# A change to a kernel

A Trainium2 kernel in raw Bass for eight cores. Each change is traced through the code before it is run; then its result is given, and at the end why.

## The inputs

From the reference program:

~~~python
D_MODEL = 1024
BATCH = 8
SEQ = 2048
DEPTH = 1
DEC_BATCH = 128
DEC_SEQ = 4
CONV_DIM = D_MODEL
CONV_WIDTH = 31
SSM_EXPAND = 2
SSM_DIM = SSM_EXPAND * D_MODEL
SSM_HEAD_DIM = 64
SSM_HEADS = SSM_DIM // SSM_HEAD_DIM
SSM_GROUPS = 8
SSM_STATE = 128
SSM_CONV_WIDTH = 4
SSM_CHUNK = 128
SSM_XBC = SSM_DIM + 2 * SSM_GROUPS * SSM_STATE
IN_SIZES = (CONV_DIM, CONV_DIM, CONV_DIM, SSM_DIM, SSM_XBC, SSM_HEADS, D_MODEL, D_MODEL)
IN_PROJ_DIM = 3 * CONV_DIM + SSM_DIM + SSM_XBC + SSM_HEADS + 2 * D_MODEL
EPS = 1e-6
def setup_inputs(seed: int = 0) -> dict:
    key = jax.random.key(seed)
    ks = jax.random.split(key, 26)
    f32 = jnp.float32
    def nrm(k, shape, s):
        return jax.random.normal(k, shape, f32) * s
    dt0 = jnp.exp(jax.random.uniform(ks[19], (DEPTH, SSM_HEADS), f32,
                                     minval=math.log(1e-3), maxval=math.log(1e-1)))
    return {
        'x_prompt': nrm(ks[0], (BATCH, SEQ, D_MODEL), 1.0),
        'x_sample': nrm(ks[1], (DEC_BATCH, DEC_SEQ, D_MODEL), 1.0),
        'c_prompt': nrm(ks[2], (BATCH, D_MODEL), 1.0),
        'c_sample': nrm(ks[3], (DEC_BATCH, D_MODEL), 1.0),
        'state_conf_conv': nrm(ks[4], (DEPTH, DEC_BATCH, CONV_WIDTH - 1, CONV_DIM), 1.0),
        'state_ssm_conv': nrm(ks[5], (DEPTH, DEC_BATCH, SSM_CONV_WIDTH - 1, SSM_XBC), 1.0),
        'state_ssm': nrm(ks[6], (DEPTH, DEC_BATCH, SSM_HEADS, SSM_HEAD_DIM, SSM_STATE), 0.1),
        'w_ada': nrm(ks[7], (DEPTH, D_MODEL, 3 * D_MODEL), 0.1 * D_MODEL ** -0.5),
        'b_ada': nrm(ks[8], (DEPTH, 3 * D_MODEL), 0.01),
        'g_pre': 1.0 + nrm(ks[9], (DEPTH, D_MODEL), 0.01),
        'g_post': 1.0 + nrm(ks[10], (DEPTH, D_MODEL), 0.01),
        'w_in': nrm(ks[11], (DEPTH, D_MODEL, IN_PROJ_DIM), D_MODEL ** -0.5),
        'conf_dw_w': nrm(ks[12], (DEPTH, CONV_WIDTH, CONV_DIM), CONV_WIDTH ** -0.5),
        'conf_dw_b': nrm(ks[13], (DEPTH, CONV_DIM), 0.01),
        'conf_ln_g': 1.0 + nrm(ks[14], (DEPTH, CONV_DIM), 0.01),
        'conf_ln_b': nrm(ks[15], (DEPTH, CONV_DIM), 0.01),
        'w_conf_out': nrm(ks[16], (DEPTH, CONV_DIM, D_MODEL), CONV_DIM ** -0.5),
        'ssm_dw_w': nrm(ks[17], (DEPTH, SSM_CONV_WIDTH, SSM_XBC), SSM_CONV_WIDTH ** -0.5),
        'ssm_dw_b': nrm(ks[18], (DEPTH, SSM_XBC), 0.01),
        'ssm_dt_bias': dt0 + jnp.log(-jnp.expm1(-dt0)),
        'ssm_a_log': jnp.log(jax.random.uniform(ks[20], (DEPTH, SSM_HEADS), f32, minval=1.0, maxval=16.0)),
        'ssm_d': 1.0 + nrm(ks[21], (DEPTH, SSM_HEADS), 0.01),
        'ssm_norm_g': 1.0 + nrm(ks[22], (DEPTH, SSM_DIM), 0.01),
        'w_ssm_out': nrm(ks[23], (DEPTH, SSM_DIM, D_MODEL), SSM_DIM ** -0.5),
        'w_o': nrm(ks[24], (DEPTH, D_MODEL, D_MODEL), D_MODEL ** -0.5),
    }
~~~

## The kernel

This version passes the check below. Parts that the changes do not touch are left out, as marked.

~~~python
import contextlib
import numpy as np
import concourse.bass as bass
import concourse.mybir as mybir
from concourse.bass_utils import run_bass_kernel_spmd
F32 = mybir.dt.float32
BF16 = mybir.dt.bfloat16
AF = mybir.ActivationFunctionType
ALU = mybir.AluOpType
D = 1024
NCORE = 8
SEQ = 2048
NT = SEQ + 64
# ... lines 14 to 17 left out
PC_CDW, PC_SDW, PC_GPRE, PC_GPOST, PC_BADA, PC_CDWB, PC_LNG, PC_LNB, PC_SDWB, PC_NG = (
# ... lines 19 to 24 left out
    def up(self, *key):
        self.n += self.step
        self.at[key] = self.n
        return self.sem, self.step
# ... lines 29 to 39 left out
def v3(ap, a):
    return ap.rearrange("p (a b) -> p a b", a=a)
def s16(ap):
    return ap.rearrange("p (a b) -> p a b", a=16)
# ... lines 44 to 47 left out
def blk(k):
    return slice(512 * k, 512 * k + 512) if k < NB else slice(SEQ, NT)
# ... lines 50 to 53 left out
def build_pass(known):
# ... lines 55 to 57 left out
    def tally(name, step=1):
        t = Tally(stack.enter_context(nc.semaphore(name)), step, None if known is None else known[name])
# ... lines 60 to 63 left out
    def din(name, shape):
        return nc.dram_tensor(name, list(shape), F32, kind="ExternalInput").ap()
    def dout(name, shape):
        return nc.dram_tensor(name, list(shape), F32, kind="ExternalOutput").ap()
    xp = din("xp", [SEQ, D])
    xs_in = din("xs", [64, D])
    kf = din("kf", [128, K_N])
    kb = din("kb", [128, 1280])
    w_dt = din("w_dt", [128, 8, 32])
    w_ada = din("w_ada", [12, 128, 8, 256])
    w_wc = din("w_wc", [8, 128, 3072])
    w_wg = din("w_wg", [8, 128, 6144])
    w_c1 = din("w_c1", [8, 128, 2048])
    w_c2 = din("w_c2", [8, 128, 3072])
    w_wo = din("w_wo", [2, 128, 4096])
    st_conf = din("st_conf", [16, 30, D])
    st_cT = din("st_cT", [8, 128, 16, 30])
    st_xT = din("st_xT", [8, 128, 192])
    st_h = din("st_h", [16, 2048, 128])
    st_hT = din("st_hT", [8, 4, 128, 1024])
# ... lines 84 to 92 left out
    def sb(name, shape, dtype, place):
        n = 1
        for d_ in shape[1:]:
            n *= d_
        off = (place[0] + 31) // 32 * 32
        place[0] = off + n * (4 if dtype == F32 else 2)
        assert place[0] <= 229344, (name, place[0])
        return nc.alloc_sbuf_tensor_at(name, list(shape), dtype, offset=off)[:]
    ps = [stack.enter_context(nc.psum_tensor("ps%d" % i, [128, 512], F32))[:] for i in range(8)]
    def psb(i):
        return ps[i].bitcast(BF16)
# ... lines 104 to 111 stand in the diff
    wdt = sb("wdt", [128, 8, 32], BF16, r0)
    epsb = sb("epsb", [128, 1], F32, r0)
    ssx = sb("ssx", [128, 3, 4], F32, r0)
    ssd = sb("ssd", [128, 4, 5], F32, r0)
    dts = sb("dts", [64, 6, 32], F32, r0)
    xtail = sb("xtail", [128, 8, 4, 3], F32, r0)
    yn_s = sb("yn_s", [128, 16, 64], BF16, r0)
    hT = sb("hT", [128, 8, NT], BF16, r0)
    v = sb("v", [128, 8, NT], BF16, r0)
    v0 = r0[0] - 8 * NT * 2
# ... lines 122 to 135 stand in the diff
    pa1 = [x0 + NT * 4]
# ... lines 137 to 146 stand in the diff
    a_up = pa[0]
    upad = [sb("upad%d" % i, [128, 30 + SEQ], BF16, pa) for i in range(2)]
    ups = [sb("ups%d" % i, [128, 16, 34], BF16, pa) for i in range(2)]
# ... lines 150 to 154 left out
    pb = [x0]
# ... lines 156 to 158 left out
    Dg = sb("Dg", [128, 4, 4, 128], BF16, pb)
    xdt = [sb("xdt%d" % i, [128, 4, 256], BF16, pb) for i in range(2)]
# ... lines 161 to 168 stand in the diff
    ytok = [sb("ytok%d" % i, [128, 4, 256], BF16, pb) for i in range(2)]
    HTbf = [sb("HTbf%d" % i, [128, 256], BF16, pb) for i in range(2)]
# ... lines 171 to 216 left out
    pe_done, act_done, dve_done, pool_done = tally("pe_done"), tally("act_done"), tally("dve_done"), tally("pool_done")
# ... lines 218 to 273 left out
    def bch(t, u, c, width):
        g, s = divmod(u, 4)
        return t[:, 4 * s + c, 4 * g:4 * g + 4].unsqueeze(2).broadcast_to([128, 4, width])
# ... lines 277 to 282 left out
    with nc.Block() as block:
        @block.tensor
        def _(e):
            SET = ((0, 1, 2), (5, 6, 7))
# ... lines 287 to 297 left out
            def pro(k):
                if k < NB:
# ... lines 300 to 305 left out
                    for q in range(4):
                        bank = (SET[k % 2] + (3 + k % 2,))[q]
# ... lines 308 to 318 left out
            def proj(m):
# ... lines 320 to 327 left out
                if m == 5:
                    e.wait_ge(*act_done["dend"])
                    e.wait_ge(*act_done["dend_s"])
# ... lines 331 to 336 left out
            def taps(m):
# ... lines 338 to 344 left out
                bank = ps[3 + m % 2]
                for tap in range(31):
                    if k < NB:
                        ins = e.matmul(bank, lhsT=Dc[cc % 2][:, tap, :], rhs=upad[cc % 2][:, 512 * k + tap:512 * k + tap + 512],
                                       start=(tap == 0), stop=(tap == 30))
                    else:
                        ins = e.matmul(s16(bank[:, 0:64]), lhsT=Dc[cc % 2][:, tap, :], rhs=ups[cc % 2][:, :, tap:tap + 4],
# ... lines 352 to 357 left out
            for m in range(40):
                if m + 1 < 5:
                    pro(m + 1)
                if m == 4:
# ... lines 362 to 367 left out
                                     start=(kc == 0), stop=(kc == 7))
                    for kc in range(8):
# ... lines 370 to 379 stand in the diff
                    proj(m + 1)
                if m != 4:
                    taps(m)
            for k in range(5):
                for cc in range(8):
# ... lines 385 to 387 left out
                    e.matmul(ps[5][:, 0:wid(k)], lhsT=onesb, rhs=ysq[cc % 2][:, 0, 0:wid(k)], start=(cc == 0), stop=(cc == 7))
                    e.matmul(ps[6][:, 0:wid(k)], lhsT=onesb, rhs=ysq[cc % 2][:, 1, 0:wid(k)], start=(cc == 0),
                             stop=(cc == 7)).then_inc(*pe_done.up("stat", k, cc))
            def item(k, u, j):
                g, s = divmod(u, 4)
                w = v3(wtile("wg", g), 8)
# ... lines 394 to 396 left out
                bank = ps[pp_bank(k, u, j)]
# ... lines 398 to 403 left out
                else:
                    c0_ = 128 * j + (512 if k == "z" else 0)
                    for kc in range(8):
                        ins = e.matmul(bank, lhsT=w[:, kc, c0_:c0_ + 128], rhs=hT[:, kc, blk(s)], start=(kc == 0), stop=(kc == 7))
                ins.then_inc(*pe_done.up(k, u, j))
            def btok(u):
# ... lines 410 to 412 left out
                for c in range(4):
                    ins = e.transpose(psb(4)[:, c * 128:(c + 1) * 128], xact[u % 2][:, 2, c * 128:(c + 1) * 128], identb)
# ... lines 415 to 421 left out
            def xtok(u):
                e.wait_ge(*dve_done["cbm", u])
                for c in range(4):
                    for j in range(2):
# ... lines 426 to 438 stand in the diff
                if n:
                    e.wait_ge(*dve_done["ytok", n - 1])
                for h in range(4):
                    e.matmul(ps[7][:, h * 64:(h + 1) * 64], lhsT=MT[c % 2][:, h, :], rhs=xdt[u % 2][:, c, h * 64:(h + 1) * 64],
# ... lines 443 to 451 left out
            def epi(u, part):
                if part == 0:
                    e.wait_ge(*pp_free("pyt", u, 0))
                    e.wait_ge(*dve_done["ytok", 4 * u + 3])
                    bank = v3(psb(pp_bank("pyt", u, 0)), 2)
                    for j in range(2):
                        for c in range(4):
                            ins = e.transpose(bank[:, j, c * 128:(c + 1) * 128], ytok[u % 2][:, c, j * 128:(j + 1) * 128], identb)
# ... lines 460 to 593 left out
        def _(e):
            SET = ((0, 1, 2), (5, 6, 7))
            e.wait_ge(*kf_in["kf"])
            e.activation(out=scT, in_=scT, func=AF.Silu).then_inc(*act_done.up("scT"))
            e.activation(out=a_bc, in_=a_bc, func=AF.Exp).then_inc(*act_done.up("a_bc"))
            e.wait_ge(*pool_done["ones"])
            def rms(k, np_):
                w = 4 if k < NB else 1
                e.wait_ge(*dve_done["ss", k])
                e.activation(out=ssx[0:np_, 1, 0:w], in_=ssx[0:np_, 0, 0:w], func=AF.Ln, bias=epsb[0:np_, :], scale=1.0 / D).then_inc(
                    *act_done.up("ln", k))
                e.wait_ge(*act_done["ln", k])
                e.activation(out=ssx[0:np_, 2, 0:w], in_=ssx[0:np_, 1, 0:w], func=AF.Exp, scale=-0.5).then_inc(*act_done.up("rs", k))
            def pro(k):
# ... lines 608 to 612 left out
                for q in range(4):
                    bank = (SET[k % 2] + (3 + k % 2,))[q]
                    e.wait_ge(*pe_done["xt", k, q])
                    for kc in (2 * q, 2 * q + 1):
                        ins = e.activation(out=hT[:, kc, blk(k)], in_=psb(bank)[:, (kc % 2) * 512:(kc % 2) * 512 + 512], func=AF.Identity,
                                           bias=modT[:, kc, 0:1], scale=G_all[:, kc, 0:1])
                ins.then_inc(*act_done.up("hT", k))
            def gates(m):
                cc, k = divmod(m, 5)
# ... lines 622 to 627 left out
            def conv_out(m):
                cc, k = divmod(m, 5)
                e.wait_ge(*pe_done["taps", m])
                e.activation(out=ycv[:, cc, blk(k)], in_=ps[3 + m % 2][:, 0:wid(k)], func=AF.Identity,
                             bias=prm[:, PC_CDWB + cc:PC_CDWB + cc + 1],
                             scale=0.5 if k < NB else 1.0).then_inc(*act_done.up("ycv", m))
            pro(0)
            gates(0)
            for m in range(40):
                if m + 1 < 5:
# ... lines 638 to 647 stand in the diff
                    e.activation(out=ecv, in_=v3(ps[5], 16), func=AF.Exp)
                    e.activation(out=cdv, in_=v3(ps[7], 16), func=AF.Exp)
                    e.activation(out=e_s, in_=ps[6][0:64, 32:64], func=AF.Exp).then_inc(*act_done.up("ec"))
                    e.wait_ge(*dve_done["dendd"])
                    e.activation(out=dendv, in_=dendv, func=AF.Exp).then_inc(*act_done.up("dend"))
                    e.activation(out=dend_s, in_=dend_s, func=AF.Exp).then_inc(*act_done.up("dend_s"))
# ... lines 654 to 666 left out
            def root(k):
                e.wait_ge(*dve_done["var", k])
                e.activation(out=mst[:, 1, 0:wid(k)], in_=mst[:, 1, 0:wid(k)], func=AF.Ln, bias=epsb).then_inc(*act_done.up("lnv", k))
                e.wait_ge(*act_done["lnv", k])
                e.activation(out=mst[:, 1, 0:wid(k)], in_=mst[:, 1, 0:wid(k)], func=AF.Exp, scale=-0.5).then_inc(*act_done.up("rstdv", k))
# ... lines 672 to 683 left out
            def item(k, u, j):
                g, s = divmod(u, 4)
                bank = ps[pp_bank(k, u, j)]
                e.wait_ge(*pe_done[k, u, j])
                if k == "p":
                    if s == 3:
                        e.activation(out=xtail[:, g, j, :], in_=bank[:, 509:512], func=AF.Copy)
                    if u >= 1:
                        e.wait_ge(*pool_done["hin", u - 1])
                    e.activation(out=xpad[u % 2][:, j, 3:515], in_=bank, func=AF.Copy).then_inc(*act_done.up("ev", "p", u, j))
                elif k == "c":
                    if u >= 2 and j < 2:
                        e.wait_ge(*dve_done["t1", u - 2])
                    col = PC_SDWB + CH(g, j)
                    e.activation(out=xact[u % 2][:, j, :], in_=bank, func=AF.Silu, bias=prm[:, col:col + 1]).then_inc(
                        *act_done.up("ev", "c", u, j))
                else:
                    if u >= 2:
                        e.wait_ge(*pool_done["yg", u - 2])
                    e.activation(out=zs[u % 2][:, j, :], in_=bank, func=AF.Silu).then_inc(*act_done.up("ev", "z", u, j))
            def decay(u, c):
                n = 4 * u + c
# ... lines 706 to 712 stand in the diff
                    e.wait_ge(*pe_done["py", n - 2])
                if u % 4 == 0 and c == 0:
# ... lines 715 to 718 left out
            def epi(u, part):
# ... lines 720 to 726 left out
                else:
# ... lines 728 to 730 left out
                    e.activation(out=rstd, in_=ps[pp_bank("pms", u, 0)], func=AF.Ln, bias=epsb, scale=1.0 / 256.0).then_inc(
                        *act_done.up("ev", "pms", u, 0))
                    e.wait_ge(*act_done["ev", "pms", u, 0])
                    e.activation(out=rstd, in_=rstd, func=AF.Exp, scale=-0.5).then_inc(*act_done.up("rstd", u))
            def step(g, k, i):
# ... lines 736 to 743 left out
                elif k == "c":
# ... lines 745 to 748 left out
                    for j in range(4):
                        col = PC_SDWB + CH(g, j)
                        ins = e.activation(out=xact_s[:, j, :], in_=ps[2][:, 64 * j:64 * j + 64], func=AF.Silu, bias=prm[:, col:col + 1])
                    ins.then_inc(*act_done.up("xact_s", g))
                elif k == "b2":
# ... lines 754 to 757 left out
                    e.activation(out=E_s.rearrange("p a b -> p (a b)"), in_=ps[2][0:64, 0:256], func=AF.Exp).then_inc(*act_done.up("E_s", g))
                    e.activation(out=cdc, in_=ps[2][:, 256:288], func=AF.Exp).then_inc(*act_done.up("cdc", g))
# ... lines 760 to 764 left out
                elif k == "ms":
# ... lines 766 to 768 left out
                    e.activation(out=rs_s, in_=ps[2][:, 0:64], func=AF.Ln, bias=epsb, scale=1.0 / 256.0).then_inc(*act_done.up("rsl", g))
                    e.wait_ge(*act_done["rsl", g])
                    e.activation(out=rs_s, in_=rs_s, func=AF.Exp, scale=-0.5).then_inc(*act_done.up("rs_s", g))
            for n in range(-1, 33):
                for s in range(8):
# ... lines 774 to 791 left out
                    if n + 1 < 32 and s == 5:
                        e.wait_ge(*pe_done["ptb", n + 1])
                        e.activation(out=Btok[(n + 1) % 2], in_=v3(psb(4)[:, 0:512], 4), func=AF.Copy).then_inc(*act_done.up("Btok", n + 1))
# ... lines 795 to 812 left out
            for i in range(17):
# ... lines 814 to 825 left out
                e.activation(out=ssd[0:np_, i % 4, 3:4], in_=ssd[0:np_, i % 4, 2:3], func=AF.Ln, bias=epsb[0:np_, :], scale=1.0 / D).then_inc(
                    *act_done.up("oln", i))
                e.wait_ge(*act_done["oln", i])
                e.activation(out=ssd[0:np_, i % 4, 4:5], in_=ssd[0:np_, i % 4, 3:4], func=AF.Exp, scale=-0.5).then_inc(*act_done.up("ors", i))
        @block.vector
        def _(e):
            SET = ((0, 1, 2), (5, 6, 7))
# ... lines 833 to 836 left out
            def pro(k):
# ... lines 838 to 850 left out
                else:
# ... lines 852 to 858 left out
                    e.tensor_tensor(out=g4(st4), in0=psb(0)[:, 0:512].rearrange("p (a b c) -> p a b c", a=8, b=16),
                                    in1=G_all[:, :, 1:17].unsqueeze(3).broadcast_to([128, 8, 16, 4]), op=ALU.mult).then_inc(*dve_done.up("st4"))
                    e.wait_ge(*dve_done["st4"])
                    e.tensor_tensor(out=g4(hT[:, :, SEQ:NT]), in0=g4(st4), in1=modT[:, 0:8, 1:17].unsqueeze(3).broadcast_to([128, 8, 16, 4]),
                                    op=ALU.add).then_inc(*dve_done.up("hTs"))
            def diag(cc):
# ... lines 865 to 867 left out
                e.tensor_tensor(out=Dc[cc % 2], in0=identb.unsqueeze(1).broadcast_to([128, 31, 128]),
                                in1=prm[:, c0_:c0_ + 241:8].unsqueeze(2).broadcast_to([128, 31, 128]), op=ALU.mult).then_inc(*dve_done.up("dc", cc))
            def glu(m):
# ... lines 871 to 882 left out
                else:
# ... lines 884 to 886 left out
                    ins = e.tensor_scalar(out=ups[cc % 2][:, :, 30:34], in0=s16(utail[:, cc, 30:94]), scalar1=0.5, scalar2=None, op0=ALU.mult)
# ... lines 888 to 892 left out
            e.tensor_tensor(out=modT[:, 0:16, :], in0=v3(ps[6][:, 0:272], 16), in1=prm[:, PC_BADA:PC_BADA + 16].unsqueeze(2).broadcast_to([128, 16, 17]),
                            op=ALU.add).then_inc(*dve_done.up("modT", 0))
            e.wait_ge(*dve_done["modT", 0])
            e.scalar_tensor_tensor(out=G_all, in0=modT[:, 8:16, :], scalar=1.0,
                                   in1=prm[:, PC_GPRE:PC_GPRE + 8].unsqueeze(2).broadcast_to([128, 8, 17]),
                                   op0=ALU.add, op1=ALU.mult).then_inc(*dve_done.up("G_all"))
            for m in range(40):
# ... lines 900 to 902 left out
                if m == 4:
                    e.wait_ge(*pe_done["ada", 11])
                    e.tensor_tensor(out=modT[:, 16:24, :], in0=v3(ps[7][:, 272:408], 8),
                                    in1=prm[:, PC_BADA + 16:PC_BADA + 24].unsqueeze(2).broadcast_to([128, 8, 17]), op=ALU.add).then_inc(
                        *dve_done.up("modT", 1))
                    e.wait_ge(*pe_done["dt"])
# ... lines 909 to 915 stand in the diff
                    e.scalar_tensor_tensor(out=dt_s, in0=dtm_s, scalar=0.0, in1=dt_s, op0=ALU.max, op1=ALU.add).then_inc(*dve_done.up("dt"))
# ... lines 917 to 931 stand in the diff
            e.tensor_scalar(out=utail, in0=utail, scalar1=0.5, scalar2=None, op0=ALU.mult).then_inc(*dve_done.up("utail"))
            def moments(k):
# ... lines 934 to 941 left out
                e.scalar_tensor_tensor(out=mst[:, 1, 0:w], in0=ps[6][:, 0:w], scalar=1.0 / D, in1=mst[:, 1, 0:w], op0=ALU.mult,
                                       op1=ALU.subtract).then_inc(*dve_done.up("var", k))
            def norm(k):
                w = wid(k)
                for cc in range(8):
                    e.tensor_tensor(out=ycv[:, cc, blk(k)], in0=ycv[:, cc, blk(k)], in1=mst[:, 0, 0:w], op=ALU.subtract).then_inc(
# ... lines 948 to 958 left out
            for k in range(5):
                moments(k)
                norm(k)
# ... lines 962 to 981 stand in the diff
                if n:
                    e.wait_ge(*dve_done["ytok", n - 1])
                e.tensor_tensor(out=hq(ytmp), in0=hq(ps[7][:, 256:512]), in1=bch(ecv, u, c, 64), op=ALU.mult).then_inc(*dve_done.up("ytmp", n))
# ... lines 985 to 987 left out
                e.tensor_tensor(out=HT[u // 4 % 2], in0=Hd, in1=ps[3][:, 0:256], op=ALU.add).then_inc(*dve_done.up("H", n))
# ... lines 989 to 991 left out
                e.tensor_tensor(out=ytok[u % 2][:, c, :], in0=ytmp, in1=ps[7][:, 0:256], op=ALU.add).then_inc(*dve_done.up("ytok", n))
            def skip(u):
# ... lines 994 to 997 left out
                pb_ = v3(psb(pp_bank("pyt", u, 0)), 2)
                for j in range(2):
                    ins = e.scalar_tensor_tensor(out=yg[:, j, :], in0=xact[u % 2][:, j, :], scalar=D_fm[:, 2 * g + j:2 * g + j + 1],
                                                 in1=pb_[:, j, :], op0=ALU.mult, op1=ALU.add)
                ins.then_inc(*dve_done.up("t1", u))
                dve_done.also("ev", "pyt", u, 0)
            def ynorm(u):
# ... lines 1005 to 1008 left out
                for j in range(2):
                    col = PC_NG + 2 * g + j
# ... lines 1011 to 1013 left out
            def step(g, k, i):
                b4 = lambda t, w: t[:, 4 * g:4 * g + 4].unsqueeze(2).broadcast_to([64, 4, w])
                if k == "x":
# ... lines 1017 to 1022 left out
                    e.tensor_tensor(out=hq(xdtd_s), in0=hq(xdt_s), in1=b4(dend_s, 64), op=ALU.mult).then_inc(*dve_done.up("xdtd_s", g))
                elif k == "b1":
# ... lines 1025 to 1030 left out
                    e.tensor_tensor(out=MT_s, in0=E_s, in1=cb_s.unsqueeze(1).broadcast_to([64, 4, 64]), op=ALU.mult).then_inc(*dve_done.up("MT_s", g))
# ... lines 1032 to 1036 left out
                elif k == "Y":
                    e.wait_ge(*pe_done["Y", "s", g, i])
                    if i:
                        e.wait_ge(*dve_done["ya", g, i - 1])
                        e.tensor_tensor(out=yts, in0=yts, in1=ps[2][0:64, 0:256], op=ALU.add).then_inc(*dve_done.up("ya", g, i))
# ... lines 1042 to 1045 left out
                    if i == 3:
# ... lines 1047 to 1050 left out
                        e.tensor_tensor(out=yk, in0=yts, in1=yacc, op=ALU.add).then_inc(*dve_done.up("yk", g))
                elif k == "S":
# ... lines 1053 to 1055 left out
                    e.tensor_tensor(out=h, in0=h, in1=ps[2], op=ALU.add).then_inc(*dve_done.up("S", g, i))
                elif k == "yt":
# ... lines 1058 to 1060 left out
                    for j in range(2):
                        ins = e.scalar_tensor_tensor(out=yg_s[:, j, :], in0=xact_s[:, j, :], scalar=D_fm[:, 2 * g + j:2 * g + j + 1],
                                                     in1=psb(2)[:, j * 64:j * 64 + 64], op0=ALU.mult, op1=ALU.add)
# ... lines 1064 to 1066 left out
                elif k == "ms":
                    e.wait_ge(*act_done["rs_s", g])
                    for j in range(2):
                        col = PC_NG + 2 * g + j
# ... lines 1071 to 1086 stand in the diff
                                back(n, 1)
                            mt(n, s)
                        if s in (1, 5, 7):
                            back(n, s // 2)
                    if s == 1 and n >= 1:
                        skip(n - 1)
# ... lines 1093 to 1100 stand in the diff
                                e.wait_ge(*dve_done["MT", 4 * n + 3])
                            e.tensor_tensor(out=cbm, in0=v3(ps[4], 4), in1=tri.unsqueeze(1).broadcast_to([128, 4, 128]), op=ALU.mult).then_inc(
                                *dve_done.up("cbm", n + 1))
                        if s == 7:
                            e.wait_ge(*pe_done["ptx", n + 1])
                            e.tensor_tensor(out=ahq(xdt[(n + 1) % 2]), in0=psb(4).rearrange("p (a h q) -> p a h q", a=4, h=4),
                                            in1=bcall(dtv, n + 1, 64), op=ALU.mult).then_inc(*dve_done.up("xdt", n + 1))
# ... lines 1108 to 1110 left out
            for m in range(80):
                dc, k = divmod(m % 40, 5)
                if m == 41:
                    e.wait_ge(*pe_done["mg", 39])
                    gp = prm[:, PC_GPOST:PC_GPOST + 8]
                    e.tensor_tensor(out=ggr, in0=modT[:, 16:24, 0:1].broadcast_to([128, 8, 128]), in1=gp.unsqueeze(2).broadcast_to([128, 8, 128]),
                                    op=ALU.mult)
                    e.tensor_tensor(out=g4(ggr_s), in0=modT[:, 16:24, 1:17].unsqueeze(3).broadcast_to([128, 8, 16, 4]),
                                    in1=gp.unsqueeze(2).unsqueeze(3).broadcast_to([128, 8, 16, 4]), op=ALU.mult).then_inc(*dve_done.up("ggr"))
# ... lines 1120 to 1123 left out
            for i in range(17):
# ... lines 1125 to 1127 left out
                e.tensor_tensor(out=s_[:, 2:3], in0=s_[:, 0:1], in1=s_[:, 1:2], op=ALU.add).then_inc(*dve_done.up("oss", i))
# ... lines 1129 to 1136 left out
        @block.gpsimd
        def _(e):
            e.dma_start(out=KB, in_=kb).then_inc(*kb_in.up("kb"))
# ... lines 1140 to 1146 stand in the diff
            e.memset(epsb, EPS).then_inc(*pool_done.up("ones"))
            for i in range(2):
# ... lines 1149 to 1164 left out
            def taps4(g):
                for j in (2, 3, 0, 1):
# ... lines 1167 to 1169 left out
                    e.tensor_tensor(out=Dg[:, j], in0=identb.unsqueeze(1).broadcast_to([128, 4, 128]),
                                    in1=prm[:, c0_:c0_ + 97:32].unsqueeze(2).broadcast_to([128, 4, 128]), op=ALU.mult).then_inc(
                        *pool_done.up("dg", g, j))
            def halo(u):
                if u >= 2:
                    e.wait_ge(*pe_done["c", u - 2, 1])
                if u % 4 == 0:
                    e.memset(xpad[u % 2][:, :, 0:3], 0.0).then_inc(*pool_done.up("hin", u))
# ... lines 1178 to 1189 stand in the diff
                    e.wait_ge(*pool_done["HT0", u // 4])
                if n:
                    e.wait_ge(*dve_done["H", n - 1])
                e.tensor_tensor(out=hq(Hd), in0=hq(HT[u // 4 % 2]), in1=bch(cdv, u, c, 64), op=ALU.mult).then_inc(*pool_done.up("Hd", n))
# ... lines 1194 to 1197 left out
            def masked_b(g, q):
# ... lines 1199 to 1201 left out
                e.tensor_tensor(out=Bm, in0=Bt_s.unsqueeze(1).broadcast_to([64, 4, 128]),
                                in1=seqm[:, 4 * q:4 * q + 4].unsqueeze(2).broadcast_to([64, 4, 128]), op=ALU.mult).then_inc(*pool_done.up("Bm", g, q))
                e.wait_ge(*h0f_in[q % 2][g, q])
                e.wait_ge(*act_done["cdc", g])
                for j in range(2):
                    h = h0f[q % 2][:, j]
                    ins = e.tensor_tensor(out=h, in0=h, in1=cdc[:, 16 * j + 4 * q:16 * j + 4 * q + 4].unsqueeze(2).broadcast_to([128, 4, 128]),
                                          op=ALU.mult)
                ins.then_inc(*pool_done.up("hsc", g, q))
            def sample(g, s, b):
                if (b, s) == (0, 0):
# ... lines 1213 to 1216 left out
                    e.tensor_copy(out=dtaB.rearrange("p j (h q) -> p (j h) q", h=2),
                                  in_=dta_s[:, 4 * g:4 * g + 4].unsqueeze(2).broadcast_to([64, 4, 64])).then_inc(*pool_done.up("R1_s", g))
# ... lines 1219 to 1225 left out
                elif (b, s) == (0, 7):
# ... lines 1227 to 1229 left out
                    e.tensor_tensor(out=Cm, in0=xact_s[:, 3, :].unsqueeze(1).broadcast_to([128, 16, 64]), in1=bmk, op=ALU.mult).then_inc(
# ... lines 1231 to 1245 left out
                    masked_b(g, 3)
                elif (b, s) == (3, 4) and g + 1 < 8:
# ... lines 1248 to 1254 stand in the diff
            e.dma_start(out=hist_s.rearrange("p a b c -> p (a b c)"), in_=st_xT[0]).then_inc(*hist_in.up(0))
            old(0, 0)
            old(0, 1)
            for n in range(-1, 33):
                for s in range(8):
# ... lines 1260 to 1268 stand in the diff
                            if g + 2 < 8:
                                fetch("wg", g + 2)
# ... lines 1271 to 1274 left out
                        if n % 4 == 3 and s == 6 and n < 31:
                            zero_state(n // 4 + 1)
# ... lines 1277 to 1284 stand in the diff
                                e.wait_ge(*pe_done["pst", 4 * n + 3])
                            e.tensor_tensor(out=ahq(xdtd), in0=ahq(xdt[(n + 1) % 2]), in1=bcall(dendv, n + 1, 64), op=ALU.mult).then_inc(
# ... lines 1287 to 1299 left out
            for dc in range(8):
                for k in range(5):
                    m = 40 + 5 * dc + k
                    e.wait_ge(*dve_done["mg", m])
                    e.tensor_tensor(out=merged[:, dc, blk(k)], in0=merged[:, dc, blk(k)], in1=sgc[m % 2][:, 0:wid(k)], op=ALU.add).then_inc(
# ... lines 1305 to 1310 left out
            for i in range(17):
# ... lines 1312 to 1314 left out
                e.tensor_tensor(out=ot[i % 4][0:np_, :], in0=ot[i % 4][0:np_, :], in1=xo[i % 4][0:np_, :], op=ALU.add).then_inc(
# ... lines 1316 to 1413 left out
def packed_constants(inp):
    i = np.arange(128)
    t = np.arange(64)
    same = t[:, None] // 4 == t[None, :] // 4
    kf = np.zeros((128, K_N), np.float32)
    kf[:, K_ID:K_ID + 128] = np.eye(128)
# ... lines 1420 to 1423 left out
    kf[:, K_PRM:K_PRM + 488] = np.concatenate(rows, axis=0).T
    kf[:, K_DTB:K_DTB + 32] = inp["ssm_dt_bias"][0]
    kf[:, K_A:K_A + 32] = inp["ssm_a_log"][0]
    kf[:, K_D:K_D + 16] = np.repeat(inp["ssm_d"][0].reshape(16, 2).T, 64, axis=0)
    kf[:64, K_BD:K_BD + 64] = same & (t[:, None] <= t[None, :])
    kf[:64, K_SAME:K_SAME + 64] = same
# ... lines 1430 to 1436 stand in the diff
    inp = {n: np.asarray(a, dtype=np.float32) for n, a in inputs.items()}
    f = np.ascontiguousarray
    w = inp["w_in"][0]
    def piece(cols):
        return cols.reshape(-1, 128, cols.shape[1]).transpose(1, 0, 2)
    def flat(*tiles):
        return np.concatenate([piece(t).reshape(128, -1) for t in tiles], axis=1)
    def cols(off, i, n=128):
        return w[:, off + n * i:off + n * i + n]
    kf, kb = packed_constants(inp)
    shared = dict(kb=kb, w_dt=f(piece(w[:, OFF_DT:OFF_DT + 32])))
    shared["w_ada"] = f(np.stack([piece(inp["w_ada"][0][:, 256 * i:256 * i + 256]) for i in range(12)]))
    shared["w_wc"] = f(np.stack([flat(np.concatenate([cols(o, i) for o in (OFF_VAL, OFF_GLU, OFF_GATE)], axis=1)) for i in range(8)]))
    shared["w_wg"] = f(np.stack([flat(np.concatenate([cols(OFF_XS, i, 256), cols(OFF_B, i), cols(OFF_C, i), cols(OFF_Z, i, 256)], axis=1))
                                 for i in range(8)]))
    shared["w_c1"] = f(np.stack([flat(inp["w_conf_out"][0][:, 128 * i:128 * i + 128], cols(OFF_MC, i)) for i in range(8)]))
    shared["w_c2"] = f(np.stack([flat(inp["w_ssm_out"][0][:, 128 * i:128 * i + 128], cols(OFF_MS, i)) for i in range(8)]))
    shared["w_wo"] = f(np.stack([flat(inp["w_o"][0][:, 512 * i:512 * i + 512]) for i in range(2)]))
    maps = []
    for c in range(NCORE):
        s = slice(16 * c, 16 * c + 16)
# ... lines 1458 to 1502 left out
~~~

## The check

Each version is built for the chip and then run in the instruction-level simulator with its race detector on. The run must end, and the outputs must be finite and agree with the reference within bounds. A version can fail by a data race, a semaphore race, a deadlock, NaN or inf, wrong values, a read of memory that it has not written, or a refusal by the build. The simulator fills memory that was never written with NaN and refuses most reads of bytes that still belong to an earlier tile.

## Change 1, to the kernel above

~~~diff
--- before.py
+++ after.py
@@ -104,8 +104,9 @@
     r0 = [16512]
     KF = sb("KF", [128, K_N], F32, r0)
     KB = sb("KB", [128, 1280], BF16, r0)
-    identb, sutb, bmk = KB[:, 0:128], KB[:, 128:256], s16(KB[:, 256:1280])
-    onesf = sb("onesf", [128, 128], F32, r0)
+    identb, trib, bmk = KB[:, 0:128], KB[:, 128:256], s16(KB[:, 256:1280])
+    dth = sb("dth", [128, 16, 32], BF16, r0)
+    dtl = sb("dtl", [128, 16, 32], BF16, r0)
     onesb = sb("onesb", [128, 128], BF16, r0)
     modT = sb("modT", [128, 24, 17], F32, r0)
     G_all = sb("G_all", [128, 8, 17], F32, r0)
@@ -122,14 +123,14 @@
     RB0 = r0[0]
     r0[0] += 24576
     c0 = r0[0]
-    dt_all = sb("dt_all", [128, 6, 16, 32], F32, r0)
+    dt_all = sb("dt_all", [128, 5, 16, 32], F32, r0)
     x0 = r0[0]
     identf, tri, sutf = KF[:, K_ID:K_ID + 128], KF[:, K_TRI:K_TRI + 128], KF[:, K_SUT:K_SUT + 128]
     prm = KF[:, K_PRM:K_PRM + 488]
     dtb_bc, a_bc, D_fm = KF[:, K_DTB:K_DTB + 32], KF[:, K_A:K_A + 32], KF[:, K_D:K_D + 16]
     scT = v3(KF[:, K_CT:K_CT + 136], 8)
     bdtri, samem, seqm = KF[0:64, K_BD:K_BD + 64], KF[0:64, K_SAME:K_SAME + 64], KF[0:64, K_SEQ:K_SEQ + 16]
-    dtv, dtav, ecv, cdv, dendv, dtalv = (dt_all[:, i] for i in range(6))
+    dtv, ecv, cdv, dendv, ncum = (dt_all[:, i] for i in range(5))
     dt_s, dta_s, e_s, dend_s, dtm_s, dtn_s = (dts[:, i] for i in range(6))
     pa = [x0]
     ycv = sb("ycv", [128, 8, NT], F32, pa)
@@ -137,10 +138,10 @@
     wa = [sb("wa%d" % i, [128, 8, 256], F32, pa1) for i in range(3)]
     xt = [sb("xt%d" % i, [128, 1024], F32, pa1) for i in range(4)]
     xn = sb("xn", [128, 4, 1024], BF16, pa1)
+    dtav = sb("dtav", [128, 16, 32], F32, list(pa1))
     xst = sb("xst", [64, 1024], F32, pa1)
     xns = sb("xns", [64, 1024], BF16, pa1)
     st4 = sb("st4", [128, 8, 64], F32, pa1)
-    dtab = sb("dtab", [128, 512], BF16, pa1)
     assert pa1[0] <= pa[0]
     pa2 = [RB0 + 12288]
     Dc = [sb("Dc0", [128, 31, 128], BF16, pa2), sb("Dc1", [128, 31, 128], BF16, pa)]
@@ -161,8 +162,6 @@
     xdtd = sb("xdtd", [128, 4, 256], BF16, pb)
     Btok = [sb("Btok%d" % i, [128, 4, 128], BF16, pb) for i in range(2)]
     cbm = sb("cbm", [128, 4, 128], F32, pb)
-    r1h = [sb("r1h%d" % i, [128, 4, 128], BF16, pb) for i in range(2)]
-    r1l = [sb("r1l%d" % i, [128, 4, 128], BF16, pb) for i in range(2)]
     Et = [sb("Et%d" % i, [128, 4, 128], F32, pb) for i in range(2)]
     MT = [sb("MT%d" % i, [128, 4, 128], BF16, pb) for i in range(2)]
     ytmp = sb("ytmp", [128, 256], F32, pb)
@@ -370,10 +369,11 @@
                         ins = e.matmul(ps[6][0:64, 0:32], lhsT=hT[:, kc, SEQ:NT], rhs=wdt[:, kc, :], start=(kc == 0), stop=(kc == 7))
                     ins.then_inc(*pe_done.up("dt"))
                     taps(4)
-                    e.wait_ge(*dve_done["dta"])
+                    e.wait_ge(*dve_done["dtl"])
                     e.wait_ge(*dve_done["modT", 1])
-                    e.matmul(ps[5], lhsT=tri, rhs=dtav.rearrange("p a b -> p (a b)"), start=True, stop=True)
-                    e.matmul(ps[7], lhsT=onesf, rhs=dtav.rearrange("p a b -> p (a b)"), start=True, stop=True)
+                    for bank, w in ((ps[5], trib), (ps[7], onesb)):
+                        e.matmul(bank, lhsT=w, rhs=dth.rearrange("p a b -> p (a b)"), start=True, stop=False)
+                        e.matmul(bank, lhsT=w, rhs=dtl.rearrange("p a b -> p (a b)"), start=False, stop=True)
                     e.matmul(ps[6][0:64, 32:64], lhsT=bdtri, rhs=dta_s, start=True, stop=True)
                     e.matmul(ps[6][0:64, 64:96], lhsT=samem, rhs=dta_s, start=True, stop=True).then_inc(*pe_done.up("cq"))
                 if m + 1 < 40:
@@ -426,13 +426,15 @@
                         ins = e.transpose(v3(psb(4), 4)[:, c, j * 128:(j + 1) * 128], xact[u % 2][:, j, c * 128:(c + 1) * 128], identb)
                 ins.then_inc(*pe_done.up("ptx", u))
             def seg(u, c):
-                e.wait_ge(*dve_done["r1h", u, c])
-                e.wait_ge(*pool_done["r1l", u, c])
+                g, s = divmod(u, 4)
                 if 4 * u + c >= 2:
                     e.wait_ge(*act_done["E", 4 * u + c - 2])
-                e.matmul(ps[5 + c % 2], lhsT=sutb, rhs=r1h[c % 2].rearrange("p a b -> p (a b)"), start=True, stop=False)
-                e.matmul(ps[5 + c % 2], lhsT=sutb, rhs=r1l[c % 2].rearrange("p a b -> p (a b)"), start=False,
-                         stop=True).then_inc(*pe_done.up("seg", 4 * u + c))
+                for h in range(4):
+                    col = slice(4 * g + h, 4 * g + h + 1)
+                    for t in (dth, dtl):
+                        ins = e.matmul(ps[5 + c % 2][:, h * 128:(h + 1) * 128], lhsT=t[:, 4 * s + c, col].broadcast_to([128, 128]), rhs=trib,
+                                       start=(t is dth), stop=(t is dtl))
+                ins.then_inc(*pe_done.up("seg", 4 * u + c))
             def back(u, c):
                 n = 4 * u + c
                 e.wait_ge(*dve_done["MT", n])
@@ -638,10 +640,10 @@
                     pro(m + 1)
                 if m == 4:
                     e.wait_ge(*dve_done["dtabs"])
-                    e.activation(out=dtalv, in_=dtalv, func=AF.Exp)
+                    e.activation(out=ncum, in_=ncum, func=AF.Exp)
                     e.activation(out=dtn_s, in_=dtn_s, func=AF.Exp).then_inc(*act_done.up("dtx"))
                     e.wait_ge(*act_done["dtx"])
-                    e.activation(out=dtv, in_=dtalv, func=AF.Ln, bias=1.0)
+                    e.activation(out=dtv, in_=ncum, func=AF.Ln, bias=1.0)
                     e.activation(out=dt_s, in_=dtn_s, func=AF.Ln, bias=1.0).then_inc(*act_done.up("dtl"))
                     conv_out(4)
                     e.wait_ge(*pe_done["cq"])
@@ -706,7 +708,11 @@
                 e.wait_ge(*pe_done["seg", n])
                 if n >= 2:
                     e.wait_ge(*dve_done["MT", n - 2])
-                e.activation(out=Et[c % 2].rearrange("p a b -> p (a b)"), in_=ps[5 + c % 2], func=AF.Exp).then_inc(*act_done.up("E", n))
+                g, s = divmod(u, 4)
+                for h in range(4):
+                    ins = e.activation(out=Et[c % 2][:, h, :], in_=ps[5 + c % 2][:, h * 128:(h + 1) * 128], func=AF.Exp,
+                                       bias=ncum[:, 4 * s + c, 4 * g + h:4 * g + h + 1])
+                ins.then_inc(*act_done.up("E", n))
             def state(u, c):
                 n = 4 * u + c
                 if n >= 2:
@@ -909,7 +915,7 @@
                     e.tensor_tensor(out=dendv, in0=v3(ps[5], 16), in1=dtb_bc.unsqueeze(1).broadcast_to([128, 16, 32]), op=ALU.add)
                     e.tensor_tensor(out=dtm_s, in0=ps[6][0:64, 0:32], in1=dtb_bc[0:64, :], op=ALU.add).then_inc(*dve_done.up("dtp"))
                     e.wait_ge(*dve_done["dtp"])
-                    e.scalar_tensor_tensor(out=dtalv, in0=dendv, scalar=-1.0, in1=dendv, op0=ALU.mult, op1=ALU.min)
+                    e.scalar_tensor_tensor(out=ncum, in0=dendv, scalar=-1.0, in1=dendv, op0=ALU.mult, op1=ALU.min)
                     e.scalar_tensor_tensor(out=dtn_s, in0=dtm_s, scalar=-1.0, in1=dtm_s, op0=ALU.mult, op1=ALU.min).then_inc(*dve_done.up("dtabs"))
                     e.wait_ge(*act_done["dtl"])
                     e.scalar_tensor_tensor(out=dtv, in0=dendv, scalar=0.0, in1=dtv, op0=ALU.max, op1=ALU.add)
@@ -917,15 +923,16 @@
                     e.wait_ge(*dve_done["dt"])
                     e.tensor_tensor(out=dtav, in0=dtv, in1=a_bc.unsqueeze(1).broadcast_to([128, 16, 32]), op=ALU.mult)
                     e.tensor_tensor(out=dta_s, in0=dt_s, in1=a_bc[0:64, :], op=ALU.mult).then_inc(*dve_done.up("dta"))
+                    e.wait_ge(*dve_done["dta"])
+                    e.tensor_copy(out=dth, in_=dtav).then_inc(*dve_done.up("dth"))
+                    e.wait_ge(*dve_done["dth"])
+                    e.tensor_tensor(out=dtl, in0=dtav, in1=dth, op=ALU.subtract).then_inc(*dve_done.up("dtl"))
                     e.wait_ge(*act_done["ec"])
-                    e.wait_ge(*dve_done["dta"])
-                    e.tensor_copy(out=dendv, in_=v3(ps[5], 16))
-                    e.tensor_copy(out=dtm_s, in_=ps[6][0:64, 32:64])
-                    e.tensor_copy(out=dtab, in_=dtav.rearrange("p a b -> p (a b)")).then_inc(*dve_done.up("dtab"))
-                    e.wait_ge(*dve_done["dtab"])
-                    e.tensor_tensor(out=dendv, in0=v3(ps[7], 16), in1=dendv, op=ALU.subtract)
+                    e.tensor_scalar(out=ncum, in0=v3(ps[5], 16), scalar1=-1.0, scalar2=None, op0=ALU.mult)
+                    e.tensor_copy(out=dtm_s, in_=ps[6][0:64, 32:64]).then_inc(*dve_done.up("ncum"))
+                    e.wait_ge(*dve_done["ncum"])
+                    e.tensor_tensor(out=dendv, in0=v3(ps[7], 16), in1=ncum, op=ALU.add)
                     e.tensor_tensor(out=dend_s, in0=ps[6][0:64, 64:96], in1=dtm_s, op=ALU.subtract).then_inc(*dve_done.up("dendd"))
-                    e.tensor_tensor(out=dtalv, in0=dtav, in1=v3(dtab, 16), op=ALU.subtract).then_inc(*dve_done.up("dtal"))
                 if m % 5 == 2 and 1 <= m // 5 < 7:
                     diag(m // 5 + 1)
             e.wait_ge(*dve_done["u", 39])
@@ -962,20 +969,14 @@
                 if k:
                     gated(k - 1)
             gated(4)
-            def r1(u, c):
-                n = 4 * u + c
-                if n >= 2:
-                    e.wait_ge(*pe_done["seg", n - 2])
-                e.tensor_tensor(out=r1h[c % 2], in0=tri.unsqueeze(1).broadcast_to([128, 4, 128]), in1=bch(dtav, u, c, 128),
-                                op=ALU.mult).then_inc(*dve_done.up("r1h", u, c))
             def mt(u, c):
                 n = 4 * u + c
                 e.wait_ge(*act_done["E", n])
                 e.wait_ge(*dve_done["cbm", u])
                 if n >= 2:
                     e.wait_ge(*pe_done["py", n - 2])
-                e.tensor_tensor(out=MT[c % 2], in0=Et[c % 2], in1=cbm[:, c:c + 1, :].broadcast_to([128, 4, 128]), op=ALU.mult).then_inc(
-                    *dve_done.up("MT", n))
+                e.scalar_tensor_tensor(out=MT[c % 2], in0=Et[c % 2], scalar=1.0, in1=cbm[:, c:c + 1, :].broadcast_to([128, 4, 128]),
+                                       op0=ALU.min, op1=ALU.mult).then_inc(*dve_done.up("MT", n))
             def back(u, c):
                 n = 4 * u + c
                 e.wait_ge(*pe_done["py", n])
@@ -1071,16 +1072,13 @@
                         ins = e.scalar_tensor_tensor(out=yn_s[:, 2 * g + j, :], in0=yg_s[:, j, :], scalar=prm[:, col:col + 1], in1=rs_s,
                                                      op0=ALU.mult, op1=ALU.mult)
                     ins.then_inc(*dve_done.up("yn_s", g))
-            e.wait_ge(*dve_done["dtal"])
             e.wait_ge(*act_done["lns", 4, 7])
             e.wait_ge(*dve_done["vt", 4])
             for n in range(-1, 33):
                 for s in range(8):
                     if 0 <= n < 32:
                         if s == 0:
-                            r1(n, 2)
                             mt(n, 0)
-                            r1(n, 3)
                             mt(n, 1)
                         if s in (2, 3):
                             if s == 3:
@@ -1093,8 +1091,6 @@
                     if s == 5 and n >= 1:
                         ynorm(n - 1)
                     if n + 1 < 32:
-                        if s in (4, 5):
-                            r1(n + 1, s - 4)
                         if s == 6:
                             e.wait_ge(*pe_done["pcb", n + 1])
                             if n >= 0:
@@ -1140,7 +1136,6 @@
             e.dma_start(out=wdt, in_=w_dt).then_inc(*kb_in.up("wdt"))
             for i in range(2):
                 e.dma_start(out=wtile("wc", i), in_=w_wc[i]).then_inc(*w_in_[i].up("wc", i))
-            e.memset(onesf, 1.0)
             e.memset(onesb, 1.0)
             for i in range(2):
                 e.memset(upad[i][:, 0:30], 0.0)
@@ -1178,12 +1173,6 @@
                 else:
                     e.wait_ge(*act_done["ev", "p", u - 1, 1])
                     e.tensor_copy(out=xpad[u % 2][:, :, 0:3], in_=xpad[(u - 1) % 2][:, :, 512:515]).then_inc(*pool_done.up("hin", u))
-            def r1(u, c):
-                n = 4 * u + c
-                if n >= 2:
-                    e.wait_ge(*pe_done["seg", n - 2])
-                e.tensor_tensor(out=r1l[c % 2], in0=tri.unsqueeze(1).broadcast_to([128, 4, 128]), in1=bch(dtalv, u, c, 128),
-                                op=ALU.mult).then_inc(*pool_done.up("r1l", u, c))
             def decayed(u, c):
                 n = 4 * u + c
                 if u % 4 == 0 and c == 0:
@@ -1248,7 +1237,7 @@
                     old(g + 1, 0)
                     old(g + 1, 1)
             e.wait_ge(*dve_done["vt", 4])
-            e.wait_ge(*dve_done["dtal"])
+            e.wait_ge(*act_done["dend_s"])
             e.wait_ge(*utail_out["u"])
             zero_state(0)
             taps4(0)
@@ -1260,9 +1249,6 @@
                     if 0 <= n < 32:
                         if s % 2 == 0:
                             decayed(n, s // 2)
-                        if s == 0:
-                            r1(n, 2)
-                            r1(n, 3)
                         if n % 4 == 3 and s == 0:
                             g = n // 4
                             e.wait_ge(*pe_done["z", n, 1])
@@ -1277,8 +1263,6 @@
                     if n + 1 < 32:
                         if s == 0:
                             halo(n + 1)
-                        if s in (4, 5):
-                            r1(n + 1, s - 4)
                         if s == 7:
                             e.wait_ge(*dve_done["xdt", n + 1])
                             if n >= 0:
@@ -1430,7 +1414,7 @@
     kf[:64, K_SEQ:K_SEQ + 16] = t[:, None] // 4 == np.arange(16)[None, :]
     kb = np.zeros((128, 1280), np.float32)
     kb[:, 0:128] = np.eye(128)
-    kb[:, 128:256] = i[:, None] > i[None, :]
+    kb[:, 128:256] = i[:, None] <= i[None, :]
     kb[:, 256:1280] = (np.arange(16)[:, None] == t[None, :] // 4).reshape(1, 1024)
     return kf, kb
 def make_in_maps(inputs):
~~~

### Trace

1. The hunks, in order.
 - Constants: `sutb` becomes `trib` in the same KB columns. `onesf` goes. `dth` and `dtl` come, bf16 [128,16,32], 1024 bytes each.
 - `dt_all` shrinks from 6 to 5 planes, and `ncum` takes the place of `dtalv`.
 - `dtav` moves to `list(pa1)`, on top of `xst`. `dtab`, `r1h` and `r1l` go.
 - PE at m == 4: the cumulative sums in ps[5] and ps[7] use bf16 hi/lo pairs.
 - PE `seg`: eight matmuls into ps[5 + c % 2], with the waits on `r1h` and `r1l` removed.
 - ACT: `ncum` as scratch for the softplus; `decay` makes four Exps, each with a bias from `ncum`.
 - DVE: `dth`, `dtl`, `ncum`, `dendv`; `r1` goes; `mt` gets `op0=ALU.min` with 1.0.
 - Pool: `r1` goes; the wait on `dtal` becomes a wait on `act_done["dend_s"]`.
 - Host: KB columns 128:256 become i <= t.

2. Space. r0 grows by 2048 - 512 = 1536 bytes, and `dt_all` loses 2048, so `x0` moves down by 512. `pa1` loses the 1024 bytes of `dtab`, and `pb` loses four buffers of 1024. These two regions shrink. `RB0` and `c0` rise by 1536; what else is placed from them is left out, so that total cannot be formed.

3. Does `dtav` collide with live data? `list(pa1)` is a copy, so `xst` starts at the same byte. From `x0` the offset is 8448 + 24576 + 16384 + 8192 = 57600, and `dtav` covers 57600 to 59648. Chunk 6 of `ycv` starts at 50688, so these bytes are chunk 6 from token 1728 and chunk 7 up to token 127.
 `xst` feeds the sample tokens, which become `hTs`. The "dt" matmul reads `hT[:, kc, SEQ:NT]`, and DVE writes `dtav` only after waiting for "dt" and then for ACT's "dtl". The data chain puts the old reads first. The waits on the `xst` side are left out, but the values themselves need that order.
 The next writer is `conv_out` at m = 33. `dtav` is last read by the `dtl` subtraction, PE waits for `dve_done["dtl"]` before "cq", and ACT waits for "cq" at m == 4. That closes it.

4. Does `ncum` lose its softplus value early? DVE writes min(-x, x), ACT does Exp in place, then `out=dtv, in_=ncum` with Ln. DVE rewrites `ncum` after ACT's "dtl" and "ec", both later than that Ln. Closed.

5. The m == 4 matmuls. ps[5] held the dt projection; DVE read it before "dtp", and PE now waits for the later `dve_done["dtl"]`. The modulation in ps[7] is covered by the kept wait for `modT`, 1. Each bank runs a start matmul, then an accumulating one, over the same 512 columns.
 ACT reads ps[5] and ps[7] until "ec"; DVE waits for "ec" before it reads them. `proj(5)` waits for "dend" and "dend_s", which follow "dendd", so PE does not overwrite during those reads. `dendv = ps[7] + ncum` is total minus cumulative, as before. The values and the order hold.

6. `seg` operands. `t[:, 4*s+c, col]` is [128,1] bf16, broadcast with step 0 along the free dimension. The partition dimension still steps one row, and both operands are bf16. Is the shared bank a trouble with four starts? The Trainium skill's PSUM page says that `first_mm` clears the bits of the whole bank but not its data. Head 0 has finished both its matmuls before head 1 starts, and columns 0:128 are not added to again. Closed.

7. `seg` values. Output [p, t] is the sum over k of dta[k, h] where k <= t, the same cumulative sum cum[t] in each partition p. Formerly `sutb` with `tri` gave cum[t] - cum[p] for t >= p, and exactly 0 for t < p. The Exp now has the bias -cum[p], so at t >= p the exponent is the same. At t < p it is cum[t] - cum[p], which is positive since dta must be negative for `ecv` to be a decay. This is followed in step 10.

8. The removed waits. For n = 0 and 1 `seg` has no wait at all; do ps[5] and ps[6] still hold statistics that DVE reads? `moments(4)` ends with "var", 4. ACT's `root(4)` waits for that before its `item` calls, and the convolution on PE needs the `xpad` that ACT evacuates. The PE loop lines that place `seg` are left out; if it stands after the "c" items, the order is covered. From n = 2, `act_done["E", n - 2]` guards the bank.
 `Et` lies over old phase-one bytes. The "c" matmuls need `Dg`, which Pool writes after `dve_done["vt", 4]`, and ACT's "c" evacuations follow them. The printed data dependencies support the order, though the placement is unseen.

9. ACT reads `ncum` as a bias. It waited for "dendd", and DVE's wait for `ncum` stands before that instruction. Pool reads `dendv` and `cdv` after `dend_s`, which is later than "dend" and "ec" on ACT. Both are closed. In `mt`, in0, in1 and output have the shapes of the removed multiply.

10. How large is cum[t] - cum[p] for t < p? At t = 0, p = 127 it is the sum of 127 values of dt times a. `ssm_a_log` gives a between 1 and 16, and dt0 runs log-uniformly from 0.001 to 0.1.
 The bias makes softplus(bias) equal dt0. The projection has weights of scale D^-0.5 on a normalised input, so it adds a value of about unit spread, and the mean dt is near 1.6 times dt0. With a = 12 and dt0 = 0.05 the sum is near 127 * 0.08 * 12 = 122. fp32 exp overflows above about 88.7.
 The threshold is roughly a * dt0 > 0.43. With a and dt0 independent, about one head in seven passes it, so about four of 32 heads. There are also 128 chunks of 128 tokens over the four groups of each sequence half to vary around the mean.

11. Correction to the last count in step 10: there are 16 chunks per head, since SEQ is 2048. The conclusion keeps: heads with overflow are expected in nearly any draw. The first such `decay` writes +inf into `Et[c % 2][:, h, :]`, an fp32 SBUF buffer.

12. Does the inf get away? `op0=ALU.min` with 1.0 turns +inf to 1, then the zero of `cbm` at t < p turns it to 0, so `MT` is finite and no inf * 0 forms. At t >= p the clamp only trims rounding above 1. So the outputs would be right if the simulator lets the value pass. The check names inf as a failure, and +inf stands in the output of an Exp instruction before the clamp. The old form never had it, as its exponents were zero there. The Trainium skill says only that `exp` overflows far positive, not what a simulator does about it.

13. Weighing. Ordering, bank use and arithmetic at the kept positions close on printed lines, apart from the unseen place of `seg` and the left-out waits on the `xst` side. The one new event that is near certain from the data is +inf in `Et` for a fast-decaying head, somewhere in the second phase. Harmless to the outputs through the clamp, it is still an inf on the way. The forecast is a failure there, with a pass as the other possibility if only outputs are tested for finiteness.

Verdict before the run: it produces NaN or inf (chance of passing: 42 in 100).

### Result

The version produced NaN or inf.

~~~text
NonfiniteError: dt.float32@ps5_set+256:[[512, 128], [1, 128]]_acted has 687 nonfinite elements, 4.193115234375%
~~~

## Trying a fix

Steps 10 and 11 found this fault. The 687 nonfinite elements are results of `decay`'s Exp on ps[5] from column 256, head 2 of an even chunk. The exponent must be capped at zero before Exp; capping on ACT adds no cross-engine wait.

~~~diff
--- before.py
+++ after.py
@@ -711,7 +711,10 @@
                 g, s = divmod(u, 4)
                 for h in range(4):
-                    ins = e.activation(out=Et[c % 2][:, h, :], in_=ps[5 + c % 2][:, h * 128:(h + 1) * 128], func=AF.Exp,
-                                       bias=ncum[:, 4 * s + c, 4 * g + h:4 * g + h + 1])
-                ins.then_inc(*act_done.up("E", n))
+                    ins = e.activation(out=Et[c % 2][:, h, :], in_=ps[5 + c % 2][:, h * 128:(h + 1) * 128], func=AF.Relu,
+                                       bias=ncum[:, 4 * s + c, 4 * g + h:4 * g + h + 1], scale=-1.0)
+                ins.then_inc(*act_done.up("fall", n))
+                e.wait_ge(*act_done["fall", n])
+                e.activation(out=Et[c % 2].rearrange("p a b -> p (a b)"), in_=Et[c % 2].rearrange("p a b -> p (a b)"), func=AF.Exp,
+                             scale=-1.0).then_inc(*act_done.up("E", n))
             def state(u, c):
                 n = 4 * u + c
@@ -929,8 +932,8 @@
                     e.tensor_tensor(out=dtl, in0=dtav, in1=dth, op=ALU.subtract).then_inc(*dve_done.up("dtl"))
                     e.wait_ge(*act_done["ec"])
-                    e.tensor_scalar(out=ncum, in0=v3(ps[5], 16), scalar1=-1.0, scalar2=None, op0=ALU.mult)
+                    e.tensor_copy(out=ncum, in_=v3(ps[5], 16))
                     e.tensor_copy(out=dtm_s, in_=ps[6][0:64, 32:64]).then_inc(*dve_done.up("ncum"))
                     e.wait_ge(*dve_done["ncum"])
-                    e.tensor_tensor(out=dendv, in0=v3(ps[7], 16), in1=ncum, op=ALU.add)
+                    e.tensor_tensor(out=dendv, in0=v3(ps[7], 16), in1=ncum, op=ALU.subtract)
                     e.tensor_tensor(out=dend_s, in0=ps[6][0:64, 64:96], in1=dtm_s, op=ALU.subtract).then_inc(*dve_done.up("dendd"))
                 if m % 5 == 2 and 1 <= m // 5 < 7:
~~~

`ncum` now holds cum[p], so Relu gives max(0, cum[p] - cum[t]) and Exp of its negative lies between 0 and 1. At t >= p the exponent is unchanged. The new wait is on ACT's own earlier instruction, so no cycle arises, and no bytes are added. What remains is a fault that the nonfinite value hid, such as the unseen place of `seg` after its removed waits or an ordering of `dtav`; a pass is likelier. Chance of passing: 82 in 100.

The patched version passed the check.

The run confirms that with exponents capped at zero no activation result is nonfinite, and that nothing hidden behind the first fault fails; the patched version was not run on a chip. The patch cures the fault. It gives up the single activation pass, since `decay` now makes four Relus, waits on `fall`, and then makes one Exp. The `ALU.min` with 1.0 in `mt` is left with at most rounding to trim. The patch's two hunks depend on each other through the sign of `ncum` and were not tested apart.

## Why change 1 failed

The change exponentiates positions that the causal mask discards. Before it, `sutb` and the `r1h`/`r1l` operands gave 0 for t < p, so no exponent exceeded 0. The deciding rule, that a nonfinite activation result stops the run whatever a later instruction makes of it, comes from the message. On a chip likely only the checker objects: the min with 1.0 and the zeros of `cbm` make those entries 0 (not run).

The trace in hindsight. The forecast before the first run was right. Steps 7, 10 and 11 decided it; step 12 rightly saw that the clamp comes after the value that the check might test. Step 10's "128 chunks" was mended by step 11 to 16 per head; 128 is the count over all eight groups, not over "the four groups of each sequence half". The result settles step 12's doubt: the simulator stops at the activation. Four steps rested in part on left-out lines: step 2 on what else is placed from `RB0` and `c0`, step 3 on the waits around `xst`, step 7 on the sign of `dtav`, step 8 on where `seg` is called. The patched version keeps `seg` without the removed waits for n = 0 and 1, and its run reported no race there.

To carry over. When a masked decay matrix is rebuilt from a difference of cumulative sums that can grow past the range of fp32 exp, bound the exponent at the masked positions before the Exp; a clamp or zero mask after it leaves an overflow that the checker reports.
